# A change to a kernel

A Trainium2 kernel in raw Bass. Each change is traced through the code before it is run; then its result is given, and at the end why.

## The inputs

From the reference program:

~~~python
D_MODEL = 1024
BATCH = 1
SEQ = 128
DEPTH = 1
DEC_BATCH = 1
DEC_SEQ = 1024
PAST_LEN = 128
F32 = jnp.float32
GRID_W = 64
EPS = 1e-6
NEG = -1e30
M_HEADS = 4
M_WIDTH = D_MODEL // 2
M_DH = M_WIDTH // M_HEADS
M_CHUNK = 64
A_HEADS = 8
A_KV = 2
A_REP = A_HEADS // A_KV
A_DH = (D_MODEL // 2) // A_HEADS
WINDOW = 128
BLOCK = 128
ROPE_BASE = 10000.0
IN_SIZES = (M_WIDTH, M_WIDTH, M_WIDTH, M_WIDTH, 4 * M_HEADS, A_HEADS * A_DH, A_KV * A_DH, A_KV * A_DH)
IN_COLS = 4 * M_WIDTH + 4 * M_HEADS + (A_HEADS + 2 * A_KV) * A_DH
N_KEYS = 128
N_EXPERTS = N_KEYS * N_KEYS
P_HEADS = 8
P_DKEY = 256
P_HALF = P_DKEY // 2
P_TOPK = 16
P_TOKBLK = 128
kernel_name = 'hybrid_mlstm_swa_peer_diffusion_step'
_drawn_inputs = setup_inputs
def setup_inputs(seed: int = 0) -> dict:
    key = jax.random.key(seed)
    ks = jax.random.split(key, 28)
    def nrm(k, shape, s=1.0):
        return (s * jax.random.normal(k, shape)).astype(F32)
    gate_base = jnp.tile(jnp.repeat(jnp.array([0.0, 3.0], F32), M_HEADS), 2)
    return {
        'x_prompt': nrm(ks[0], (BATCH, SEQ, D_MODEL)),
        'x_sample': nrm(ks[1], (DEC_BATCH, DEC_SEQ, D_MODEL)),
        'c': nrm(ks[2], (DEC_BATCH, D_MODEL)),
        'cache_attn_k': nrm(ks[3], (DEC_BATCH, DEPTH, PAST_LEN, A_KV, A_DH)),
        'cache_attn_v': nrm(ks[4], (DEC_BATCH, DEPTH, PAST_LEN, A_KV, A_DH)),
        'state_mlstm_C': nrm(ks[5], (DEC_BATCH, DEPTH, 2, M_HEADS, M_DH, M_DH)),
        'state_mlstm_n': nrm(ks[6], (DEC_BATCH, DEPTH, 2, M_HEADS, M_DH)),
        'state_mlstm_m': nrm(ks[7], (DEC_BATCH, DEPTH, 2, M_HEADS)),
        'c_ctx': nrm(ks[8], (D_MODEL,)),
        'w_ada': nrm(ks[9], (DEPTH, D_MODEL, 6 * D_MODEL), D_MODEL ** -0.5),
        'b_ada': nrm(ks[10], (DEPTH, 6 * D_MODEL), 0.01),
        'norm1_g': 1.0 + nrm(ks[11], (DEPTH, D_MODEL), 0.05),
        'norm2_g': 1.0 + nrm(ks[12], (DEPTH, D_MODEL), 0.05),
        'w_in': nrm(ks[13], (DEPTH, D_MODEL, IN_COLS), D_MODEL ** -0.5),
        'b_gates': gate_base + nrm(ks[14], (DEPTH, 4 * M_HEADS), 0.5),
        'mh_norm_g': 1.0 + nrm(ks[15], (DEPTH, M_WIDTH), 0.05),
        'q_norm_g': 1.0 + nrm(ks[16], (DEPTH, A_DH), 0.05),
        'k_norm_g': 1.0 + nrm(ks[17], (DEPTH, A_DH), 0.05),
        'sink_logits': nrm(ks[18], (DEPTH, A_HEADS)),
        'w_out': nrm(ks[19], (DEPTH, D_MODEL, D_MODEL), D_MODEL ** -0.5),
        'peer_w_q': nrm(ks[20], (DEPTH, D_MODEL, P_HEADS * P_DKEY), D_MODEL ** -0.5),
        'peer_sub_a': nrm(ks[21], (DEPTH, N_KEYS, P_HALF), P_HALF ** -0.5),
        'peer_sub_b': nrm(ks[22], (DEPTH, N_KEYS, P_HALF), P_HALF ** -0.5),
        'peer_u': nrm(ks[23], (DEPTH, N_EXPERTS, D_MODEL), D_MODEL ** -0.5),
        'peer_v': nrm(ks[24], (DEPTH, N_EXPERTS, D_MODEL), P_HEADS ** -0.5),
    }
def setup_inputs(seed=0):
    import zlib
    import numpy as np
    out = dict(_drawn_inputs(seed))
    spreads = {}
    factors = {'state_mlstm_C': 5.638,
     'state_mlstm_n': 8.0,
     'state_mlstm_m': 8.0,
     'mh_norm_g': 3.198,
     'q_norm_g': 7.988,
     'sink_logits': 44.354}
    for name, (base, spread) in spreads.items():
        noise = np.random.default_rng([zlib.crc32(name.encode()), seed]).standard_normal(out[name].shape)
        drawn = base * np.exp(spread * noise) if base else spread * noise
        out[name] = __import__('jax').numpy.asarray(drawn.astype(out[name].dtype))
    for name, factor in factors.items():
        out[name] = (out[name] * factor).astype(out[name].dtype)
    return out
~~~

## The kernel

This version passes the check below. Parts that the changes do not touch are left out, as marked.

~~~python
from contextlib import ExitStack
from itertools import chain
import numpy as np
import concourse.bass as bass
from concourse import mybir
ALU = mybir.AluOpType
ACT = mybir.ActivationFunctionType
AX = mybir.AxisListType
F32 = mybir.dt.float32
U32 = mybir.dt.uint32
P = 128
D = 1024
KD = D // P
TILES = 9
COND = 2
MH, MW = 4, 512
AH, AKV, ADH = 8, 2, 64
QKH = AH + AKV
PH, TOPK = 8, 16
SLOTS = PH * TOPK
GROUP = 8
NSIDE = 2 * PH
ADA = 6 * D
IN_COLS = 4 * MW + QKH * ADH + AKV * ADH + 4 * MH
C_Q, C_K, C_V, C_O, C_A, C_R = (i * 512 for i in range(6))
REST = IN_COLS - C_R
EPS = 1e-6
NEG = -1e30
C1 = P + 1
NC = 2
TOKS = P // NC
SPAN = SLOTS // NC
# ... lines 33 to 35 left out
    def __init__(self, eng, sem, per=0, t=0, tick=None):
        self.eng, self.sem, self.base, self.k, self.tick = eng, sem, t * per, 0, tick
    def link(self, ins):
        self.k += 1
        ins.then_inc(self.sem, 1)
        self.eng.wait_ge(self.sem, self.base + self.k)
        if self.tick is not None:
            self.eng.sem_inc(self.tick, 1)
def conditioning(nc, g, io):
    CH = 512
    NCH = ADA // CH
    RING = 3
    with ExitStack() as ctx:
        def sb(name, shape, dt=F32):
            return ctx.enter_context(nc.sbuf_tensor(name, shape, dt))
        def sem(name):
            return ctx.enter_context(nc.semaphore(name))
# ... lines 53 to 63 left out
        acc = [ctx.enter_context(nc.psum_tensor(f"ada_acc{j}", [P, CH], F32)) for j in range(RING)]
        colT = ctx.enter_context(nc.psum_tensor("ada_colT", [P, 4, KD, COND], F32))
        rowB = [ctx.enter_context(nc.psum_tensor(f"ada_rowB{j}", [P, CH], F32)) for j in range(2)]
# ... lines 67 to 197 left out
def project_in(nc, g, io):
    with ExitStack() as ctx:
        def sb(name, shape, dt=F32):
            return ctx.enter_context(nc.sbuf_tensor(name, shape, dt))
        def sem(name):
            return ctx.enter_context(nc.semaphore(name))
        def psum(name):
            return ctx.enter_context(nc.psum_tensor(name, [P, 512], F32))
# ... lines 206 to 249 left out
        MID = 6
        with nc.Block() as block:
# ... lines 252 to 255 left out
                def load(t, first=False):
                    if not first:
                        sp.wait_ge(s_xT, t)
                    sp.dma_start(xn[:], io.x[t]).then_inc(s_x, 16)
                    if not first:
                        sp.wait_ge(s_rope, t)
                    sp.dma_start(trig[:], io.trig[t]).then_inc(s_trig, 16)
# ... lines 263 to 268 left out
                def tile(t):
                    pool.wait_ge(s_x, t * 16 + 16)
                    pool.tensor_tensor(xn[:], xn[:], g.rstd[:, bass.ds(t, 1)].to_broadcast([P, D]),
                                       ALU.mult).then_inc(s_xn, 1)
                    pool.wait_ge(s_normed, t + 1)
                    pool.sem_inc(g.s_tick, 1)
                    src = heads[:, 0:QKH * ADH].rearrange("p (h s c) -> p h s c", s=2, c=ADH // 4)
                    dst = turned[:].rearrange("p (h s c) -> p h s c", s=2, c=ADH // 4)
                    pool.tensor_copy(dst[:, :, 0, :], src[:, :, 1, :])
                    pool.tensor_copy(dst[:, :, 1, :], src[:, :, 0, :]).then_inc(s_swap, 1)
# ... lines 279 to 282 left out
            def _(pe):
                pe.wait_ge(g.s_w_in, 16 * KD)
                def tile(t, first=False):
# ... lines 286 to 293 left out
                    for b, (c0, n) in enumerate(((C_A, 512), (C_R, REST), (C_Q, 512), (C_K, 512), (C_V, 512), (C_O, 512))):
                        if b >= 3 or not first:
                            if b < 2:
                                pe.wait_ge(s_za, t * 4 - 2 + b)
# ... lines 298 to 368 left out
            def _(dve):
# ... lines 370 to 373 left out
                def tile(t, cnd, first=False):
# ... lines 375 to 382 left out
                    NQ = AH * ADH
                    NK = QKH * ADH
# ... lines 385 to 426 left out
def mlstm(nc, g, io):
    ROW = TILES * P
    with ExitStack() as ctx:
        def sb(name, shape, dt=F32):
            return ctx.enter_context(nc.sbuf_tensor(name, shape, dt))
        def sem(name):
            return ctx.enter_context(nc.semaphore(name))
        def psum(name, shape):
            return ctx.enter_context(nc.psum_tensor(name, shape, F32))
# ... lines 436 to 488 left out
        MID = 3
        with nc.Block() as block:
            def tiles(t):
                return (t, 0 if t == 0 else TILES - t)
            @block.sync
            def _(sp):
# ... lines 495 to 497 left out
                def load(t, first=False):
                    for d in range(2):
                        ti = tiles(t)[d]
                        if not first:
                            sp.wait_ge(s_o, t * 4 - 2 + 2 * d)
                            sp.wait_ge(s_gk, t * 2 - 1 + d)
                        sp.dma_start(qkT[d][:].rearrange("p h n -> p (h n)"), g.qkT_dram[ti]).then_inc(s_ld[d], 16)
                        sp.dma_start(kk[d][:].rearrange("p h n -> p (h n)"), g.kv_dram[ti, :, 0:MW]).then_inc(s_ld[d], 16)
                        sp.dma_start(v1[d][:, :, 0:P], g.kv_dram[ti, :, MW:2 * MW].rearrange("p (h n) -> p h n", h=MH)
                                     ).then_inc(s_ld[d], 16)
# ... lines 508 to 560 left out
                pool.memset(c_new[0][:], 0.0)
                pool.memset(c_new[1][:], 0.0).then_inc(s_ones, 1)
                pool.wait_ge(s_rows, 2)
                def step(t, first=False):
                    for d in range(2):
                        u = t * 2 + d
                        if not first:
                            pool.wait_ge(s_col, u - 1)
                        pool.tensor_copy(rfix[d][:], rows[d][:, tiles(t)[d] * P:tiles(t)[d] * P + P]).then_inc(s_r, 1)
                    for d in range(2):
                        u = t * 2 + d
                        pool.wait_ge(s_cols, u + 1)
                        pool.wait_ge(s_ld[d], t * 48 + 48)
                        if not first:
                            pool.wait_ge(s_c, u * 2 - 2)
                        pool.tensor_tensor(gk[d][:], kk[d][:], cols[d][:, 3, :].unsqueeze(2).to_broadcast([P, MH, P]),
                                           ALU.mult).then_inc(s_gk, 1)
                step(0, True)
                for t in range(1, TILES):
                    step(t)
            @block.tensor
            def _(pe):
                pe.wait_ge(s_ones, 1)
                pe.wait_ge(s_rows, 2)
                pe.wait_ge(s_in, 48)
                def step(t, state, first=False):
                    for d in range(2):
                        u = t * 2 + d
                        new = first and d == 0
                        ti = tiles(t)[d]
                        end = P - 1 if d == 0 else 0
                        pe.wait_ge(s_r, u + 1)
                        if not new:
                            pe.wait_ge(s_cols, u)
                        pe.transpose(misc[:, 0:P], rfix[d][:], g.ident[:])
                        for h in range(MH):
                            mm = pe.matmul(misc[:, P + h:P + h + 1], g.sel[:, h, :], inter[d][:, ti * P + end:ti * P + end + 1],
                                           start=True, stop=True)
                        mm.then_inc(s_col, 1)
                        if not new:
                            pe.wait_ge(s_e, u)
                        for h in range(MH):
                            pe.matmul(eP[:, h, :], g.sel[:, h, :], negM[d][:, ti * P:ti * P + P], start=(h == 0), stop=False)
                        mask = g.neg_after if d == 0 else g.neg_before
                        pe.matmul(eP[:].rearrange("p h n -> p (h n)"), g.ident[:], mask[:].rearrange("p h n -> p (h n)"),
                                  start=False, stop=True).then_inc(s_eP, 1)
                        pe.wait_ge(s_ld[d], t * 48 + 48)
                        if not new:
                            pe.wait_ge(s_s, u)
                        for h in range(MH):
                            mm = pe.matmul(qkP[:, h, :], qkT[d][:, MH + h, :], qkT[d][:, h, :], start=True, stop=True)
                        mm.then_inc(s_qk, 1)
                        if not first:
                            pe.wait_ge(s_cn, u * 4 - 4)
                        for p in range(2):
                            if not new:
                                pe.wait_ge(s_t, u * 2 - 1 + p)
                            for j in range(2):
                                h = 2 * p + j
                                mm = pe.matmul(iP[p][:, j, 0:C1], qkT[d][:, h, :], state[d][:, h, :], start=True, stop=True)
                            mm.then_inc(s_i, 1)
                        for p in range(2):
                            pe.wait_ge(s_gk, u + 1)
                            if not (new and p == 0):
                                pe.wait_ge(s_cn, u * 4 + 2 * p)
                            for j in range(2):
                                h = 2 * p + j
                                mm = pe.matmul(cP[:, j, 0:C1], gk[d][:, h, :], v1[d][:, h, :], start=True, stop=True)
                            mm.then_inc(s_c, 1)
                            pe.wait_ge(s_s, u + 1)
                            if not new:
                                pe.wait_ge(s_n, u * 2 - 1 + p)
                            for j in range(2):
                                h = 2 * p + j
                                mm = pe.matmul(oP[p][:, j, 0:C1], sT[d][:, h, :], v1[d][:, h, :], start=True, stop=True)
                            mm.then_inc(s_o, 1)
                step(0, c_new, True)
                for t in range(1, TILES):
                    step(t, c_run)
            @block.vector
            def _(dve):
                c = Count(dve, s_dve)
                c.link(dve.memset(mprev[0][:], NEG))
                for d in range(2):
                    lf = g.grow[2 * d + 1]
                    c.link(dve.scalar_tensor_tensor(cum[d][:], lf[:], -1.0, lf[:], ALU.mult, ALU.max))
                c.link(dve.memset(mprev[1][:], NEG))
                for d in range(2):
                    c.link(dve.memset(rows[d][:], 0.0))
                c.link(dve.memset(keep[:], 1.0))
                c.link(dve.memset(keep[:].rearrange("h (c n) -> h c n", n=P)[:, :, 0:1], 0.0))
                dve.wait_ge(s_in, 48)
                for d in range(2):
                    li, lf = g.grow[2 * d], g.grow[2 * d + 1]
                    end = P - 1 if d == 0 else 0
                    def run(a, lo, hi):
                        return a[:, lo:hi] if d == 0 else a[:, lo:hi][:, ::-1]
                    def chunks(a):
                        return a.rearrange("h (c n) -> h c n", n=P)
                    dve.wait_ge(s_ln, d + 1)
                    c.link(dve.scalar_tensor_tensor(lf[:], lf[:], 0.0, cum[d][:], ALU.min, ALU.subtract))
                    c.link(dve.tensor_tensor_scan(run(cum[d], 0, ROW), keep[:], run(lf, 0, ROW), 0.0,
                                                  ALU.mult, ALU.add))
                    c.link(dve.tensor_tensor_scan(run(mx[d], 0, P), run(lf, 0, P), run(li, 0, P), NEG, ALU.add, ALU.max))
                    c.link(dve.tensor_tensor_scan(run(mx[d], P, ROW), run(lf, P, ROW), run(li, P, ROW), m0[:, d:d + 1],
                                                  ALU.add, ALU.max))
                    seed = 1 if d == 0 else TILES - 1
                    c.link(dve.tensor_copy(mprev[d][:, seed:seed + 1], m0[:, d:d + 1]))
                    ends = chunks(mx[d][:])[:, :, end]
                    if d == 0:
                        c.link(dve.tensor_copy(mprev[d][:, 2:TILES], ends[:, 1:TILES - 1]))
                    else:
                        c.link(dve.tensor_copy(mprev[d][:, 1:TILES - 1], ends[:, 2:TILES]))
                    c.link(dve.tensor_tensor(rows[d][0:MH, :], li[:], cum[d][:], ALU.subtract))
                    c.link(dve.tensor_tensor(negM[d][:], cum[d][:], mx[d][:], ALU.subtract))
                    c.link(dve.tensor_tensor(chunks(inter[d][:]), chunks(negM[d][:]),
                                             mprev[d][:].unsqueeze(2).to_broadcast([MH, TILES, P]), ALU.add))
                    dve.tensor_copy(rows[d][32:32 + MH, :], inter[d][:])
                    dve.tensor_scalar(rows[d][64:64 + MH, :], mx[d][:], -1.0, None, ALU.mult)
                    last_negM = chunks(negM[d][:])[:, :, end:end + 1].to_broadcast([MH, TILES, P])
                    dve.tensor_tensor(chunks(rows[d][96:96 + MH, :]), chunks(rows[d][0:MH, :]), last_negM,
                                      ALU.add).then_inc(s_rows, 1)
                def step(t, state, first=False):
                    for d in range(2):
                        u = t * 2 + d
                        cc = Count(dve, s_mid, MID, u)
                        ti = tiles(t)[d]
                        dve.wait_ge(s_qk, u + 1)
                        dve.wait_ge(s_e, u + 1)
                        if not first:
                            dve.wait_ge(s_o, u * 2 - 2)
                        dve.tensor_tensor(sT[d][:], qkP[:], ew[d][:], ALU.mult).then_inc(s_s, 1)
                        for p in range(2):
                            dve.wait_ge(s_c, u * 2 + (p + 1))
                            dve.wait_ge(s_cols, u + 1)
                            for j in range(2):
                                h = 2 * p + j
                                dve.scalar_tensor_tensor(state[d][:, h, :], state[d][:, h, :], cols[d][:, 4, h:h + 1],
                                                         cP[:, j, 0:C1], ALU.mult, ALU.add).then_inc(s_cn, 1)
                            dve.wait_ge(s_t, u * 2 + (p + 1))
                            dve.wait_ge(s_o, u * 2 + (p + 1))
                            nv = num[d][:, 2 * p:2 * p + 2, :]
                            dve.tensor_tensor(nv, nv, oP[p][:, :, 0:C1], ALU.add).then_inc(s_n, 1)
                        dve.wait_ge(s_n, u * 2 + 2)
                        cc.link(dve.scalar_tensor_tensor(den[d][:], num[d][:, :, P], -1.0, num[d][:, :, P], ALU.mult, ALU.max))
                        cc.link(dve.tensor_tensor(den[d][:], den[d][:], cols[d][:, 2, :], ALU.max))
                        cc.link(dve.reciprocal(den[d][:], den[d][:]))
                        dve.tensor_tensor(h_dir[d][:, ti, :].rearrange("p (h n) -> p h n", h=MH), num[d][:, :, 0:P],
                                          den[d][:].unsqueeze(2).to_broadcast([P, MH, P]), ALU.mult).then_inc(s_h, 1)
                step(0, c_new, True)
                for t in range(1, TILES):
                    step(t, c_run)
def mix_and_experts(nc, g, io):
    GROUP = 8
    DEPTH = GROUP // NC
    PAIRS = SLOTS // NC
    SUBS = 19
    STEPS = 44
    NG = NSIDE // 4
    WQ = 2
    STREAMED = 4
    FILL = 8
    LOW = -3.0e38
    GATES = 2 * COND
    def due(t, r):
        return (t < 2 and r % 4 != 3) or t == 2
    def drive(begin, pair, end, mixer, route):
        subs = chain.from_iterable(mixer(t) for t in range(TILES))
        for _ in range(SUBS):
            next(subs)
        steps = route(0)
        for k in range(STEPS):
            next(steps, None)
            if k < 2 * SUBS:
                next(subs)
        for _ in steps:
            pass
        for t in range(TILES):
            begin(t)
            steps = route(t + 1) if t + 1 < TILES else iter(())
            for r in range(PAIRS):
                pair(t, r)
                next(steps, None)
                if due(t, r):
                    next(subs, None)
            for _ in steps:
                pass
            end(t)
    with ExitStack() as ctx:
        def sb(name, shape, dt=F32, **kw):
            return ctx.enter_context(nc.sbuf_tensor(name, shape, dt, **kw))
        def sem(name):
            return ctx.enter_context(nc.semaphore(name))
        def psum(name, shape=(P, 512)):
            return ctx.enter_context(nc.psum_tensor(name, list(shape), F32))
        ring = [sb(f"fx_ring{i}", [P, 2 * D]) for i in range(GROUP)]
        h2r = [sb(f"fx_h2_{i}", [P, D]) for i in range(NC)]
        xo = sb("fx_x1", [P, D])
        gate2 = sb("fx_gate2", [P, D])
        wsel = sb("fx_weighted_pick", [P, 2 * FILL, TOKS])
        pick = sb("fx_pick", [P, TOKS])
        dot = sb("fx_dot", [P, 2 * FILL])
        gelu = sb("fx_gelu", [P, 2 * FILL])
        eidx = [sb(f"fx_eidx{i}", [P, SLOTS], U32) for i in range(2)]
        gates = [sb(f"fx_gates{i}", [P, SLOTS]) for i in range(2)]
        subT = sb("rt_subT", [P, 2, P])
        hq2T = sb("rt_h2T", [P, KD, P])
        qT = [sb(f"rt_qT{i}", [P, 4, P]) for i in range(2)]
        sc = sb("rt_scores", [P, NSIDE, P])
        cand = sc[:].rearrange("p (h s) k -> p h (s k)", s=2)
        rest = sb("rt_rest", [P, 4, TOPK * TOPK])
        flat = rest[:].rearrange("p h k -> p (h k)")
        srest = flat[:, 0:4 * P].rearrange("p (h k) -> p h k", h=4)
        val = sb("rt_val", [P, NSIDE, TOPK])
        idx = sb("rt_idx", [P, NSIDE, TOPK], U32)
        idf = sb("rt_idf", [P, NSIDE, TOPK])
        top = sb("rt_top", [P, PH, TOPK])
        pos = sb("rt_pos", [P, PH, TOPK], U32)
        psel = sb("rt_pos_part", [P, 2, SLOTS], U32)
        pself = sb("rt_pos_partf", [P, 2, SLOTS])
        iota = sb("rt_iota", [P, TOPK])
        ab = sb("rt_ab", [P, 2, SLOTS])
        gsum = sb("rt_gsum", [P, PH])
        gex = sb("rt_gexp", [P, PH, TOPK])
        with ExitStack() as early:
            def esb(name, shape, dt=F32):
                return early.enter_context(nc.sbuf_tensor(name, shape, dt, side="right"))
            wq = [esb(f"rt_wq{i}", [P, KD, P]) for i in range(WQ)]
            w_out = esb("at_w_out", [P, KD, D])
            aq = esb("at_qT", [P, AH // 2, P])
            mask = esb("at_mask", [P, 4 * P])
            ckT = esb("at_cache_kT", [P, P])
            cv = esb("at_cache_v", [P, AKV * ADH])
            sink = esb("at_sink", [P, AH])
            mhg = esb("at_mh_g", [P, KD // 2])
            gate1 = esb("at_gate1", [P, D])
            s = [esb(f"at_s{i}", [P, 4 * P]) for i in range(2)]
            pT = [esb(f"at_pT{i}", [P, 4 * P]) for i in range(2)]
            mxs = esb("at_max", [P, AH])
            nmx = esb("at_negmax", [P, AH])
            rs = esb("at_sum", [P, AH])
            es = esb("at_sink_exp", [P, AH])
            hq = esb("at_h_square", [P, MW])
            sg = esb("at_sigmoid", [P, MW])
            hr = esb("at_hrms", [P, MH])
            mix = esb("at_mix", [P, D])
            mixT = esb("at_mixT", [P, KD, P])
            x1 = esb("at_x1", [P, D])
            xn = esb("at_xn", [P, D])
            ss = esb("at_ss", [P, 1])
        h2T = mixT
        h2 = xn
        hs = mix[:, 0:MW]
        w_q = sb("rt_w_q", [P, KD, 2 * D], side="right")
        acc = [psum(f"fx_acc{i}") for i in range(2)]
        ST = [psum(f"at_sP{i}") for i in range(2)]
        aP = psum("at_aP")
        qP = [psum(f"rt_qP{i}", (P, 4, P)) for i in range(2)]
        cP = psum("rt_cP", (P, 4, P))
        s_small = sem("fx_small_in")
        s_const = sem("fx_const_ready")
        s_wo = sem("at_w_out_in")
        s_wom = sem("at_w_out_scaled")
        s_g1 = sem("at_gate1_in")
        s_g2 = sem("fx_gate2_in")
        s_q = sem("at_q_in")
        s_mk = sem("at_mask_in")
        s_hl = sem("at_h_in")
        s_mo = sem("at_o_in")
        s_x = sem("at_x_in")
        s_sc = sem("at_scores_done")
        s_s = sem("at_s_ready")
        s_nm = sem("at_negmax_ready")
        s_p = sem("at_p_ready")
        s_pTp = sem("at_p_turned")
        s_pT = sem("at_pT_ready")
        s_pv = sem("at_pv_done")
        s_pool = sem("at_pool_chain")
        s_hs = sem("at_h_squared")
        s_hm = sem("at_h_meansq")
        s_hrt = sem("at_h_sqrt")
        s_sge = sem("at_gate_exp")
        s_hr = sem("at_h_rms_ready")
        s_mixm = sem("at_mix_mlstm")
        s_dif = sem("at_sink_diff")
        s_es = sem("at_sink_exp_done")
        s_mixa = sem("at_mix_attn")
        s_mT = sem("at_mix_turned")
        s_mTa = sem("at_mixT_act")
        s_mTd = sem("at_mixT_dve")
        s_wo_mm = sem("at_w_out_done")
        s_x1 = sem("at_x1_ready")
        s_sq = sem("at_x1_squared")
        s_ms = sem("at_x1_meansq")
        s_rt = sem("at_x1_sqrt")
        s_xn = sem("at_xn_ready")
        s_xT = sem("at_xn_turned")
        s_hTa = sem("at_h2T_act")
        s_hTd = sem("at_h2T_dve")
        s_h2p = sem("at_h2_turned")
        s_h2a = sem("at_h2_act")
        s_h2d = sem("at_h2_dve")
        s_x1o = sem("at_x1_stored")
        s_hTo = sem("at_h2T_stored")
        s_h2o = sem("at_h2_stored")
        s_att = sem("at_dve_chain")
        s_wq = [sem(f"rt_wq_in{i}") for i in range(WQ)]
        s_wqr = sem("rt_w_q_in")
        s_hT = sem("rt_h2T_in")
        s_qd = sem("rt_query_done")
        s_qT = sem("rt_qT_ready")
        s_c = sem("rt_scores_done")
        s_cs = sem("rt_scores_ready")
        s_mid = sem("rt_dve_chain")
        s_gd = sem("rt_gate_diff")
        s_ge = sem("rt_gate_exp")
        s_route = sem("rt_route_done")
        s_g = [sem(f"fx_fetched{i}") for i in range(GROUP)]
        s_h = sem("fx_h2_in")
        s_xi = sem("fx_x1_in")
        s_fill = sem("fx_gates_filled")
        s_dot = sem("fx_dot_ready")
        s_gelu = sem("fx_gelu_ready")
        s_diag = sem("fx_weights_ready")
        s_acc = sem("fx_pair_done")
        s_gated = sem("fx_gated")
        s_out = sem("fx_out_ready")
        s_st = sem("fx_stored")
        with nc.Block() as block:
            @block.sync
            def _(sp):
                def load_head(t):
                    if t:
                        sp.wait_ge(s_sc, t * AH)
                    sp.dma_start(aq[:].rearrange("p h n -> p (h n)"), g.aqT_dram[t]).then_inc(s_q, 16)
                    if t:
                        sp.wait_ge(s_mT, t)
                    sp.dma_start(hs, g.h_dram[0, t]).then_inc(s_hl, 16)
                    if t:
                        sp.wait_ge(s_hm, t)
                    sp.dma_start(hq[:], g.h_dram[1, t]).then_inc(s_hl, 16)
                    if t:
                        sp.wait_ge(s_mixm, t)
                    sp.dma_start(sg[:], g.kv_dram[t, :, 2 * MW:3 * MW]).then_inc(s_mo, 16)
                    if t in (0, 1, 2, TILES - 1):
                        if t:
                            sp.wait_ge(s_s, t * AH)
                        sp.dma_start(mask[:], io.att_mask[t]).then_inc(s_mk, 16)
                def mixer(t):
                    for k in range(SUBS):
                        if k == 11 and t + 1 < TILES:
                            load_head(t + 1)
                        if k == 15:
                            sp.wait_ge(s_x1, t * 2 + 2)
                            sp.dma_start(g.x1_dram[t], x1[:]).then_inc(s_x1o, 16)
                            if t == 0:
                                sp.dma_start(gate1[:], g.gate_dram[1]).then_inc(s_g1, 16)
                        if k == 17:
                            sp.wait_ge(s_hTa, t + 1)
                            sp.wait_ge(s_hTd, t + 1)
                            sp.dma_start(g.h2T_dram[t], h2T[:].rearrange("p k n -> p (k n)")).then_inc(s_hTo, 16)
                            if t + 1 < TILES:
                                sp.wait_ge(s_x1o, t * 16 + 16)
                                sp.wait_ge(s_xn, t + 1)
                                sp.dma_start(x1[:], io.x[t + 1]).then_inc(s_x, 16)
                        if k == 18:
                            sp.wait_ge(s_h2a, t + 1)
                            sp.wait_ge(s_h2d, t + 1)
                            sp.dma_start(g.h2_dram[t], h2[:]).then_inc(s_h2o, 16)
                        yield
                def chunk(m):
                    if m < NSIDE * STREAMED:
                        if m >= WQ:
                            sp.wait_ge(s_qd, m - WQ + 1)
                        i = m % NSIDE
                        src = io.w_q[:, i * P:(i + 1) * P].rearrange("(k p) n -> p k n", p=P)
                        sp.dma_start(wq[m % WQ][:], src).then_inc(s_wq[m % WQ], 16)
                def route(t):
                    if t:
                        sp.wait_ge(s_qd, t * NSIDE)
                    sp.wait_ge(s_hTo, t * 16 + 16)
                    sp.dma_start(hq2T[:].rearrange("p k n -> p (k n)"), g.h2T_dram[t]).then_inc(s_hT, 16)
                    for k in range(NSIDE):
                        chunk(t * NSIDE + k + WQ)
                        yield
                    if t == STREAMED - 1:
                        for _ in range(6):
                            yield
                        sp.wait_ge(s_qd, NSIDE * STREAMED)
                        sp.wait_ge(s_h2o, TILES * 16)
                        sp.wait_ge(s_hTo, TILES * 16)
                        sp.wait_ge(s_x1o, TILES * 16)
                        for k in range(KD):
                            sp.dma_start(w_q[:, k, :], io.w_q[k * P:(k + 1) * P, :]).then_inc(s_wqr, 16)
                def begin(t):
                    sp.wait_ge(s_h2o, t * 16 + 16)
                    if t:
                        sp.wait_ge(s_dot, t * SLOTS)
                    for cg in range(NC):
                        for half in range(NC):
                            sp.dma_start(h2r[cg][half * TOKS:(half + 1) * TOKS, :], g.h2_dram[t, cg * TOKS:(cg + 1) * TOKS, :]
                                         ).then_inc(s_h, 16)
                    if t:
                        sp.wait_ge(s_out, t)
                        sp.dma_start(io.y[t - 1], xo[:]).then_inc(s_st, 16)
                        if t == 1:
                            sp.dma_start(gate2[:], g.gate_dram[COND + 1]).then_inc(s_g2, 16)
                        sp.wait_ge(s_st, t * 16)
                    sp.wait_ge(s_x1o, t * 16 + 16)
                    sp.dma_start(xo[:], g.x1_dram[t]).then_inc(s_xi, 16)
                def pair(t, r):
                    pass
                def end(t):
                    if t == TILES - 1:
                        sp.wait_ge(s_out, TILES)
                        sp.dma_start(io.y[t], xo[:]).then_inc(s_st, 16)
                        sp.wait_ge(s_st, TILES * 16)
                for cg in range(AKV):
                    half = slice(cg * ADH, (cg + 1) * ADH)
                    sp.dma_start(ckT[half, :], io.cache_kT[half, cg, :]).then_inc(s_small, 16)
                sp.dma_start(cv[:], io.cache_v).then_inc(s_small, 16)
                sp.dma_start(sink[:], io.sink).then_inc(s_small, 16)
                load_head(0)
                sp.dma_start(mhg[:], io.mh_g[0:1, :].rearrange("o (k p) -> p (o k)", p=P),
                             allow_slow_non_contiguous=True).then_inc(s_small, 16)
                sp.dma_start(x1[:], io.x[0]).then_inc(s_x, 16)
                sp.dma_start(gate1[:], g.gate_dram[0]).then_inc(s_g1, 16)
                for k in range(KD):
                    sp.dma_start(w_out[:, k, :], io.w_out[k * P:(k + 1) * P, :]).then_inc(s_wo, 16)
                sp.dma_start(subT[:], io.subT).then_inc(s_small, 16)
                sp.dma_start(gate2[:], g.gate_dram[COND]).then_inc(s_g2, 16)
                for m in range(WQ):
                    chunk(m)
                drive(begin, pair, end, mixer, route)
            @block.gpsimd
            def _(pool):
                c = Count(pool, s_pool)
                def mixer(t):
                    for k in range(SUBS):
                        if k == 3:
                            pool.wait_ge(s_hl, t * 32 + 32)
                            c.link(pool.tensor_tensor(hs, hs, hq[:], ALU.add))
                            pool.tensor_tensor(hq[:], hs, hs, ALU.mult).then_inc(s_hs, 1)
                        if k == 10:
                            pool.wait_ge(s_hr, t + 1)
                            hv = hs.rearrange("p (h n) -> p h n", h=MH)
                            c.link(pool.tensor_tensor(hv, hv, hr[:].unsqueeze(2).to_broadcast([P, MH, P]), ALU.mult))
                            pool.tensor_tensor(hs, hs, sg[:], ALU.mult).then_inc(s_mixm, 1)
                        yield
                def route(t):
                    return iter(())
                def begin(t):
                    pool.wait_ge(s_route, t + 1)
                def pair(t, r):
                    n = t * PAIRS + r
                    if n >= DEPTH:
                        pool.wait_ge(s_acc, n - DEPTH + 1)
                    for cg in range(NC):
                        i = r * NC + cg
                        j = i % GROUP
                        pool.indirect_dma_start(out=ring[j][:], out_offset=None, in_=io.uv,
                                                in_offset=bass.IndirectOffsetOnAxis(ap=eidx[t % 2][:, i:i + 1], axis=0),
                                                ).then_inc(s_g[j], 16)
                def end(t):
                    pass
                pool.iota(iota[:], pattern=[[1, TOPK]], base=0, channel_multiplier=0,
                          allow_small_or_imprecise_dtypes=True).then_inc(s_const, 1)
                drive(begin, pair, end, mixer, route)
            @block.tensor
            def _(pe):
                def mixer(t):
                    def score(h):
                        if h < 2 and t:
                            pe.wait_ge((s_h2d, s_h2a)[h], t)
                        if h >= 2:
                            pe.wait_ge(s_pT, t * AH + (h - 1))
                        grp = h // (AH // AKV)
                        half = slice(grp * ADH, (grp + 1) * ADH)
                        lhs = aq[half, h % (AH // AKV), :]
                        pe.matmul(ST[h % 2][:, 0:P], lhs, ckT[half, :], start=True, stop=True)
                        pe.matmul(ST[h % 2][:, P:4 * P], lhs, g.akT[half, t * P:t * P + 3 * P],
                                  start=True, stop=True).then_inc(s_sc, 1)
                    def turn(h):
                        pe.wait_ge(s_p, t * AH + (h + 1))
                        for j in range(4):
                            mm = pe.transpose(ST[h % 2][:, j * P:(j + 1) * P], s[h % 2][:, j * P:(j + 1) * P], g.ident[:])
                        mm.then_inc(s_pTp, 1)
                    def values(h):
                        pe.wait_ge(s_pT, t * AH + (h + 1))
                        if t and h == 0:
                            pe.wait_ge(s_mixa, t)
                        c0 = (h // (AH // AKV)) * ADH
                        for j in range(4):
                            rhs = cv[:, c0:c0 + ADH] if j == 0 else g.av[:, t + (j - 1), c0:c0 + ADH]
                            mm = pe.matmul(aP[:, h * ADH:(h + 1) * ADH], pT[h % 2][:, j * P:(j + 1) * P], rhs,
                                           start=(j == 0), stop=(j == 3))
                        mm.then_inc(s_pv, 1)
                    if t == 0:
                        pe.wait_ge(s_small, 96)
                    pe.wait_ge(s_q, t * 16 + 16)
                    score(0)
                    score(1)
                    yield
                    for i in range(4):
                        turn(2 * i)
                        turn(2 * i + 1)
                        values(2 * i)
                        yield
                        values(2 * i + 1)
                        if i < 3:
                            score(2 * i + 2)
                            score(2 * i + 3)
                        yield
                    yield
                    pe.wait_ge(s_mixm, t + 1)
                    pe.wait_ge(s_mixa, t + 1)
                    for k in range(KD):
                        mm = pe.transpose(ST[k // 4][:, (k % 4) * P:(k % 4 + 1) * P], mix[:, k * P:(k + 1) * P], g.ident[:])
                    mm.then_inc(s_mT, 1)
                    yield
                    pe.wait_ge(s_wom, 1)
                    pe.wait_ge(s_mTd, t + 1)
                    pe.wait_ge(s_mTa, t + 1)
                    for half in range(2):
                        for k in range(KD):
                            mm = pe.matmul(ST[half][:], mixT[:, k, :], w_out[:, k, half * 512:(half + 1) * 512],
                                           start=(k == 0), stop=(k == KD - 1))
                            if k == 3:
                                yield
                        mm.then_inc(s_wo_mm, 1)
                        yield
                    yield
                    yield
                    pe.wait_ge(s_xn, t + 1)
                    for k in range(KD):
                        mm = pe.transpose(ST[k // 4][:, (k % 4) * P:(k % 4 + 1) * P], xn[:, k * P:(k + 1) * P], g.ident[:])
                    mm.then_inc(s_xT, 1)
                    yield
                    pe.wait_ge(s_hTa, t + 1)
                    pe.wait_ge(s_hTd, t + 1)
                    for k in range(KD):
                        mm = pe.transpose(ST[k // 4][:, (k % 4) * P:(k % 4 + 1) * P], h2T[:, k, :], g.ident[:])
                    mm.then_inc(s_h2p, 1)
                    yield
                def route(t):
                    for k in range(STEPS):
                        if k < NSIDE:
                            b, j = k // 4, k % 4
                            m = t * NSIDE + k
                            if j == 0 and t * NG + b >= 2:
                                pe.wait_ge(s_qT, t * NG + b - 1)
                            if k == 0:
                                pe.wait_ge(s_hT, t * 16 + 16)
                            if t < STREAMED:
                                pe.wait_ge(s_wq[m % WQ], 16 * (m // WQ + 1))
                            else:
                                pe.wait_ge(s_wqr, 16 * KD)
                            for kk in range(KD):
                                lhs = wq[m % WQ][:, kk, :] if t < STREAMED else w_q[:, kk, k * P:(k + 1) * P]
                                mm = pe.matmul(qP[b % 2][:, j, :], lhs, hq2T[:, kk, :], start=(kk == 0), stop=(kk == KD - 1))
                            mm.then_inc(s_qd, 1)
                        b = (k - 7) // 4
                        if (k - 7) % 4 == 0 and 0 <= b < NG:
                            pe.wait_ge(s_qT, t * NG + (b + 1))
                            if t * NG + b:
# ... lines 1126 to 1130 left out
                def begin(t):
                    if t:
                        pe.wait_ge(s_gated, t * 2)
                def pair(t, r):
                    pe.wait_ge(s_diag, t * PAIRS + r + 1)
                    for b in range(2):
                        for cg in range(NC):
                            i = r * NC + cg
                            mm = pe.matmul(acc[b][cg * TOKS:(cg + 1) * TOKS, :], wsel[:, i % (2 * FILL), :],
                                           ring[i % GROUP][:, D + b * 512:D + (b + 1) * 512],
                                           start=(r == 0), stop=(r == PAIRS - 1))
                    mm.then_inc(s_acc, 1)
                def end(t):
                    pass
# ... lines 1145 to 1147 left out
            def _(act):
                def mixer(t):
                    cnd = min(t, 1)
                    act.wait_ge(s_mo, t * 16 + 16)
                    act.activation(sg[:], sg[:], ACT.Exp, scale=-1.0).then_inc(s_sge, 1)
                    yield
                    for i in range(4):
                        for h in (2 * i, 2 * i + 1):
                            act.wait_ge(s_nm, t * AH + (h + 1))
                            act.activation(s[h % 2][:], s[h % 2][:], ACT.Exp, bias=nmx[:, h:h + 1],
                                           accum_out=rs[:, h:h + 1]).then_inc(s_p, 1)
                        if i == 3:
                            act.wait_ge(s_dif, t + 1)
                            act.activation(es[:], es[:], ACT.Exp).then_inc(s_es, 1)
                        for h in (2 * i, 2 * i + 1):
                            act.wait_ge(s_pTp, t * AH + (h + 1))
                            if t * AH + h >= 2:
                                act.wait_ge(s_pv, t * AH + (h - 1))
                            act.activation(pT[h % 2][:], ST[h % 2][:], ACT.Copy).then_inc(s_pT, 1)
                            if i == 2 and h == 5:
                                act.wait_ge(s_hm, t + 1)
                                act.activation(hr[:], hr[:], ACT.Sqrt).then_inc(s_hrt, 1)
                            yield
                    yield
                    act.wait_ge(s_mT, t + 1)
                    if t:
                        act.wait_ge(s_hTo, t * 16)
                    act.activation(mixT[:, 4:8, :].rearrange("p k n -> p (k n)"), ST[1][:], ACT.Copy).then_inc(s_mTa, 1)
                    yield
                    yield
                    yield
                    yield
                    act.wait_ge(s_x1, t * 2 + 2)
                    act.activation(xn[:], x1[:], ACT.Square, accum_out=ss[:]).then_inc(s_sq, 1)
                    yield
                    act.wait_ge(s_ms, t + 1)
                    act.activation(ss[:], ss[:], ACT.Sqrt).then_inc(s_rt, 1)
                    yield
                    yield
                    act.wait_ge(s_xT, t + 1)
                    for k in range(4, KD):
                        last = act.activation(h2T[:, k, :], ST[1][:, (k - 4) * P:(k - 3) * P], ACT.Identity,
                                              bias=g.shift[:, 1, k, cnd:cnd + 1], scale=g.scale[:, 1, k, cnd:cnd + 1])
                    last.then_inc(s_hTa, 1)
                    yield
                    act.wait_ge(s_h2p, t + 1)
                    act.activation(h2[:, 512:D], ST[1][:], ACT.Copy).then_inc(s_h2a, 1)
                    yield
                def route(t):
                    for k in range(STEPS):
                        b = k // 4 - 1
                        if k % 4 == 0 and 0 <= b < NG:
                            act.wait_ge(s_qd, t * NSIDE + 4 * b + 4)
                            if t * NG + b >= 2:
                                act.wait_ge(s_c, t * NG + b - 1)
                            act.activation(qT[b % 2][:], qP[b % 2][:], ACT.Copy).then_inc(s_qT, 1)
                        b = k // 4 - 2
                        if k % 4 == 0 and 0 <= b < NG:
                            act.wait_ge(s_c, t * NG + (b + 1))
                            if t:
# ... lines 1208 to 1213 left out
                def begin(t):
                    pass
                def pair(t, r):
                    n = t * PAIRS + r
                    sl = slice((NC * r) % (2 * FILL), (NC * r) % (2 * FILL) + NC)
                    act.wait_ge(s_dot, (n + 1) * NC)
                    act.activation(gelu[:, sl], dot[:, sl], ACT.Gelu_apprx_tanh).then_inc(s_gelu, 1)
                    act.wait_ge(s_fill, n * NC // FILL + 1)
                    act.wait_ge(s_gelu, n + 1)
                    for i in range(sl.start, sl.stop):
                        last = act.activation(wsel[:, i, :], wsel[:, i, :], ACT.Copy, scale=gelu[:, i:i + 1])
                    last.then_inc(s_diag, 1)
                def end(t):
                    pass
                drive(begin, pair, end, mixer, route)
            @block.vector
            def _(dve):
# ... lines 1231 to 1235 left out
                    def scored(h):
                        dve.wait_ge(s_sc, t * AH + (h + 1))
                        if t * AH + h >= 2:
                            dve.wait_ge(s_pTp, t * AH + (h - 1))
                        dve.tensor_tensor_reduce(out=s[h % 2][:], in0=ST[h % 2][:], in1=mask[:], scale=float(ADH) ** -0.5,
                                                 scalar=sink[:, h:h + 1], op0=ALU.add, op1=ALU.max,
                                                 accum_out=mxs[:, h:h + 1]).then_inc(s_s, 1)
                        dve.wait_ge(s_s, t * AH + (h + 1))
                        dve.tensor_scalar(nmx[:, h:h + 1], mxs[:, h:h + 1], -1.0, None, ALU.mult).then_inc(s_nm, 1)
# ... lines 1245 to 1337 left out
                def route(t):
# ... lines 1339 to 1360 left out
                    HH = PH // 2
# ... lines 1362 to 1381 left out
                    HS = PH // NC
# ... lines 1383 to 1391 left out
                def begin(t):
                    dve.wait_ge(s_h, (t + 1) * 16 * NC * NC)
# ... lines 1394 to 1410 left out
                def end(t):
                    dve.wait_ge(s_acc, (t + 1) * PAIRS)
                    dve.wait_ge(s_xi, t * 16 + 16)
                    dve.wait_ge(s_g2, 16 + 16 * min(t, 1))
                    for b in range(2):
                        hc = slice(b * 512, (b + 1) * 512)
                        dve.tensor_tensor(flat[:, hc], acc[b][:], gate2[:, hc], ALU.mult).then_inc(s_gated, 1)
                    dve.wait_ge(s_gated, t * 2 + 2)
                    dve.tensor_tensor(xo[:], xo[:], flat, ALU.add).then_inc(s_out, 1)
# ... lines 1420 to 1427 left out
def program(nc, tensors):
# ... lines 1429 to 1454 left out
    with ctx:
        def sb(name, shape, dt=F32):
            return ctx.enter_context(nc.sbuf_tensor(name, shape, dt))
        def dram(name, shape):
            return nc.dram_tensor(name, shape, F32, kind="Internal").ap()
# ... lines 1460 to 1464 left out
        g.s_w_in = ctx.enter_context(nc.semaphore("w_in_in"))
        g.s_tick = ctx.enter_context(nc.semaphore("tick"))
        g.s_new_kv = ctx.enter_context(nc.semaphore("new_kv_ready"))
# ... lines 1468 to 1475 left out
        with ExitStack() as mixers:
            def msb(name, shape, dt=F32):
                return mixers.enter_context(nc.sbuf_tensor(name, shape, dt))
            g.akT = msb("att_kT", [P, (TILES + 2) * P])
            g.av = msb("att_v", [P, TILES + 2, AKV * ADH])
            with ExitStack() as state:
                def ssb(name, shape, dt=F32):
                    return state.enter_context(nc.sbuf_tensor(name, shape, dt))
# ... lines 1484 to 1487 left out
                with ExitStack() as weights:
                    g.w_in = weights.enter_context(nc.sbuf_tensor("w_in", [P, KD, IN_COLS], F32, side="right"))
# ... lines 1490 to 1494 left out
def layout(inputs):
    A = {k: np.asarray(v) for k, v in inputs.items()}
    def spread(a, n=P):
        return np.broadcast_to(a, (n,) + a.shape)
    def cols(a):
        return a.reshape(a.shape[0], KD, P).transpose(2, 0, 1)
    GRID_W = 64
    T = (TILES - 1) * P
# ... lines 1503 to 1526 left out
    return {
# ... lines 1528 to 1534 left out
        "head_norm": spread(np.concatenate([np.tile(A["q_norm_g"][0], AH), np.tile(A["k_norm_g"][0], AKV)])),
# ... lines 1536 to 1548 left out
OUTS = {
# ... lines 1550 to 1554 left out
def kernel(**inputs):
# ... lines 1556 to 1559 left out
    for name, a in layout(inputs).items():
        a = np.ascontiguousarray(a)
        arrays[f"arg_{name}"] = a
        tensors[name] = nc.dram_tensor(f"arg_{name}", a.shape, mybir.dt.from_np(a.dtype), kind="ExternalInput").ap()
    for name, shape in OUTS.items():
        tensors[name] = nc.dram_tensor(f"result_{name}", shape, F32, kind="ExternalOutput").ap()
# ... lines 1566 to 1569 left out
    cn = cn.transpose(0, 2, 1, 3)[None, None]
    return (y[0][None], y[1:].reshape(1, (TILES - 1) * P, D),
            kv[:, :half].reshape(1, 1, P, AKV, ADH), kv[:, half:].reshape(1, 1, P, AKV, ADH),
            np.ascontiguousarray(cn[..., :P]), np.ascontiguousarray(cn[..., P]), m[..., 0].reshape(1, 1, 2, MH))
~~~

## The check

Each version is built for the chip and then run in the instruction-level simulator with its race detector on. The run must end, and the outputs must be finite and agree with the reference within bounds. A version can fail by a data race, a semaphore race, a deadlock, NaN or inf, wrong values, a read of memory that it has not written, or a refusal by the build. The simulator fills memory that was never written with NaN and refuses most reads of bytes that still belong to an earlier tile. The race detector takes semaphore waits and drains, with what follows from them, as order. Queue order serves between TensorE's matmuls and transposes, except in the row-tile case below; on another engine it does not order a compute instruction's write after an earlier compute instruction's read, whatever the distance. It also counts as data races, when nothing orders them, two engines on one PSUM bank and 32-partition quadrant, reads included; two matmuls from different row tiles of one tiling mode into one bank and quadrant; and two Pool instructions in which different Q7 cores both read or both write the same 16 partitions, the cores being counted from each operand's start partition. A wait on an engine's compute instruction covers its earlier compute instructions. Most reads of SBUF or PSUM bytes last written under another tensor's name are refused, padding included.

## Change 1, to the kernel above

~~~diff
--- before.py
+++ after.py
@@ -718,12 +718,12 @@
     STEPS = 44
     NG = NSIDE // 4
     WQ = 2
-    STREAMED = 4
+    STREAMED = 3
     FILL = 8
     LOW = -3.0e38
     GATES = 2 * COND
     def due(t, r):
-        return (t < 2 and r % 4 != 3) or t == 2
+        return t < 2
     def drive(begin, pair, end, mixer, route):
         subs = chain.from_iterable(mixer(t) for t in range(TILES))
         for _ in range(SUBS):
@@ -944,7 +944,7 @@
                         chunk(t * NSIDE + k + WQ)
                         yield
                     if t == STREAMED - 1:
-                        for _ in range(6):
+                        for _ in range(36):
                             yield
                         sp.wait_ge(s_qd, NSIDE * STREAMED)
                         sp.wait_ge(s_h2o, TILES * 16)
~~~

### Trace

1. Hunks. (a) `STREAMED` 4→3: bounds `chunk` (buffers `wq`, semaphores `s_wq`), selects `wq` or `w_q` in PE `route`, sets the tile whose sp `route` fills `w_q`, and sets the `s_qd` threshold there. (b) `due`: mixer stages now go with every pair of t=0 and t=1, none at t=2. (c) The yields before the `w_q` load go from 6 to 36.

2. Are all mixer stages still issued? The total is 9·19 = 171. `drive` issues 19, then 38 with `k < 2 * SUBS`, which is 57 (tiles 0 to 2). 114 remain. The old rule gave 48+48 at t=0,1 and the last 18 at t=2, r=17. The new rule gives 64 at t=0 and 50 at t=1, so the last stage falls at t=1, r=49. Later calls are `next(subs, None)`, harmless.

3. Where does the `w_q` load now fall? It sits in sp `route(2)`, driven during t=1. Sixteen yields for k=0..15, then 36, occupy calls 1..52. Call 53 is at r=52 of 64. Is the final sp mixer stage already on the queue? Stage 18 of tile 8 is at r=49 and issues `sp.dma_start(g.h2_dram[t], h2[:])`. So `sp.wait_ge(s_h2o, TILES * 16)` at r=52 waits for 144, all of whose DMAs sp has issued. With only 6 yields the wait would have come at r=22, before its producers; 36 avoids that. Margin: three slots.

4. Can the sp stall at r=52 close a cycle? Sp waits for `s_qd` 48, made by PE at t=1, r=15, and for the tile 8 stores. Those need act and DVE stages at r=49 or earlier. sp `pair` is `pass`; its next work is `begin(2)`. Gathers are issued by Pool, whose `pair` waits only for `s_acc` and whose `begin` waits only for `s_route`. Nothing other engines need by r=49 lies behind this stall.

5. Chunk counts. The largest m issued passes `m < NSIDE * STREAMED`, so m=0..47. Last trips: `route(2)` k=13 issues m=47 after `s_qd` ≥ 46; k=14 and 15 issue nothing. PE at m=47 waits for `s_wq[1]` ≥ 16·24 = 384; odd m from 1 to 47 are 24 loads, 384. For m=46, `s_wq[0]` likewise reaches 384. A middle trip, m=20: sp waits for `s_qd` ≥ 19; PE waits for `s_wq[0]` ≥ 176 from m=0,2,..20, eleven loads. Balanced.

6. PE `route(3)` runs at t=2, takes `w_q` and waits `pe.wait_ge(s_wqr, 16 * KD)` = 128. Eight DMAs give 8·16, issued at t=1, r=52. The wait asks for the full total, as the Trainium skill's DMA page requires for landed data. Later tiles only read it.

7. `w_q` is a right-side tensor of 8·2048·4 = 64 KiB, over the closed `early` tensors. Which of their accesses could be open? `wq`: PE reads up to m=47, closed by `s_qd` 48. `mixT`/`h2T`: stored under `s_hTo` 144, and transposed before `s_h2p`, which act and DVE await before `s_h2a`/`s_h2d`, which sp awaits before the h2 store. `xn`/`h2`: closed by `s_h2o` 144. `x1`: store closed by `s_x1o` 144; the Square read precedes `s_sq` on act, before act's later `s_h2a`. `w_out`, `s`, `pT`, `aq`, `cv`: PE work earlier than its last `s_h2p`. Pool's `hq`, `sg`, `mix`: `s_mixm` is awaited by PE before `s_mT`. The set is complete with `s_qd` at 48, since no query after m=47 reads `wq`.

8. Does any early name get used after r=49? Act's and PE's mixers are exhausted, sp `load_head` stops at t+1=8, and `chunk` stops at 47. `hq2T`, `qT`, `sc` and `rest` are left-side tensors. None remains.

9. Denser mixing: do new adjacent slots at r%4=3 reorder dependencies? Every engine calls pair, route, sub in that order per slot. Route depends on mixing through `s_hTo` of tile t; `route(1)` needs tile 1, `route(2)` tile 2, both in the first 57 stages. `begin(3)` needs `s_h2o` 64; all nine tiles are mixed by then. A sub in slot 3 follows pair and route of slot 3 everywhere. Mixer PSUM (`ST`, `aP`) is disjoint from `acc`, `qP`, `cP`: eight banks in all. No reversal appears.

10. DVE mixer, route and pair are partly left out; whether their scratch interacts cannot be read. The printed stages already interleave with route in `drive`'s opening loop.

11. Forecast: sizes and operands are unchanged. The riskiest new access is the `w_q` load at t=1, r=52, closed by `s_qd` 48 and the three waits for 144, all satisfiable from r=49. The version should end with correct values.

Verdict before the run: it passes the check (chance of passing: 91 in 100).

### Result

The version passed the check. It also gave the right result on a Trainium2 chip.

## Why change 1 passed

A near version deadlocked:

~~~text
DeadlockException: Deadlock detected!
simulate(): machine quiescent with 10 timeline(s) still parked — deadlock:
  Core 0: SP waits for an instruction of its own.
  The program has branches, so an instruction said to be still to come may never run.
  Core 0: SP is stuck at I-3034 (EventSemaphore, just before kernel.py:954): at_h2_stored (Sem223) is 112 and must be >= 144. SP I-3063 (DMACopy, kernel.py:929) would add 16, but comes 20 instructions after this wait, on the same engine; 1 more instruction would add to it.
[cut]
~~~

From that version to this one:

~~~diff
--- before.py
+++ after.py
@@ -945,5 +945,5 @@
                         yield
                     if t == STREAMED - 1:
-                        for _ in range(6):
+                        for _ in range(36):
                             yield
                         sp.wait_ge(s_qd, NSIDE * STREAMED)
~~~

The tightest place is the late `w_q` load in sp `route(2)`. It waits for `sp.wait_ge(s_h2o, TILES * 16)`, 144, and sp itself issues the stores that raise this count. The wait must therefore come after sp's last mixer stage.

Opening stages: 19 + 38 = 57. With `return t < 2`, t=0 adds 64, and the remaining 50 of 171 run at t=1, r=0 to 49. Sixteen chunk yields plus `for _ in range(36):` put the waits at r=52, three slots after the last `h2` store is queued.

With `for _ in range(6):` they come at r=22, before that slot's stage. By then 57 + 64 + 22 = 143 stages are issued: seven whole tiles (133) and ten stages of the eighth. Seven stores give 112, exactly the message's value. SP I-3063 lies 20 instructions behind the wait on the same engine, and one more store follows; both are needed for 144.

The rule comes from code and message: an engine cannot pass a wait whose increments it issues later. In the kernel before the change, the load fell in `route(3)` at t=2, r=22, and the last stage came at t=2, r=17.

The waits for `s_qd` 48 and for the three stores at 144 also cover the reuse of the early tensors' space by `w_q`.

The trace in hindsight. The forecast was right. Step 3 decided it: last stage at r=49, load at r=52, and r=22 with six yields, which the near run confirms through its 112. Recounted: 57, 64 and 50 stages; m=47 with `s_qd` 46 and `s_wq[1]` 384; m=20 with 19 and 176; 128 for `s_wqr`; 64 KiB for `w_q`; eight PSUM banks. Step 10 left DVE scratch open because its lines are left out; the pass settles that for the checker, and the separate chip run gave the right result. Step 7's account for DVE and step 9's slot order for DVE rest partly on left-out lines.

To carry over. When a load placed by counted yields waits on stores that the same engine issues from another interleaved generator, recount the slot of the last store and the slot of the wait after any change to either schedule.
